# A change to a kernel

A Trainium2 kernel in Tile. Each change is traced through the code before it is run; then its result is given, and at the end why.

## The inputs

From the reference program:

~~~python
D_MODEL = 1024
BATCH = 1
SEQ = 256
DEPTH = 2
GRID_W = 64
CTX_LEN = 256
HEAD_DIM = 64
N_MIXERS = 4
GROUP_W = D_MODEL // N_MIXERS
ROPE_THETA = 10000.0
EPS = 1e-6
NEG_INF = -1e30
SWA_HEADS = GROUP_W // HEAD_DIM
SWA_KV_HEADS = SWA_HEADS // 2
SWA_WINDOW = 128
SWA_BLOCK = 128
GDN_HEADS = GROUP_W // HEAD_DIM
GDN_DK = HEAD_DIM
GDN_DV = HEAD_DIM
GDN_CONV = 5
GDN_CHUNK = 64
MLA_HEADS = GROUP_W // HEAD_DIM
MLA_Q_RANK = D_MODEL // 4
MLA_KV_RANK = D_MODEL // 8
MLA_NOPE = HEAD_DIM
MLA_ROPE = HEAD_DIM // 2
MLA_V = HEAD_DIM
MLA_BLOCK = 128
RET_HEADS = GROUP_W // HEAD_DIM
RET_DK = HEAD_DIM
RET_DV = HEAD_DIM
RET_CHUNK = 64
D_FF = 7 * D_MODEL // 2
N_EXPERTS = 8
TOP_K = 2
D_IN = sum(PROJ_SIZES)
kernel_name = 'hybrid_parallel_head_diffusion_trunk'
~~~

The reference program's inputs, by name, type and shape:

~~~text
x: float32 [1, 256, 1024]
c: float32 [1, 1024]
ctx: float32 [1, 256, 1024]
c_ctx: float32 [1024]
w_mod: float32 [2, 1024, 6144]
b_mod: float32 [2, 6144]
norm1: float32 [2, 1024]
norm2: float32 [2, 1024]
w_in: float32 [2, 1024, 2992]
w_out: float32 [2, 1024, 1024]
swa_sink: float32 [2, 4]
gdn_conv: float32 [2, 5, 768]
gdn_a_log: float32 [2, 2, 4]
gdn_dt_bias: float32 [2, 2, 4]
gdn_norm: float32 [2, 64]
mla_q_norm: float32 [2, 256]
mla_kv_norm: float32 [2, 128]
mla_w_q_up: float32 [2, 256, 384]
mla_w_kv_up: float32 [2, 128, 512]
ret_log_decay: float32 [2, 2, 4]
ret_norm: float32 [2, 256]
ffn_w_gate: float32 [1, 1024, 3584]
ffn_w_up: float32 [1, 1024, 3584]
ffn_w_down: float32 [1, 3584, 1024]
moe_router: float32 [1, 1024, 8]
moe_w_gate: float32 [1, 8, 1024, 3584]
moe_w_up: float32 [1, 8, 1024, 3584]
moe_w_down: float32 [1, 8, 3584, 1024]
final_norm: float32 [1024]
~~~

## The kernel

This version passes the check below. Parts that the changes do not touch are left out, as marked.

~~~python
from contextlib import ExitStack
import numpy as np
import concourse.bacc
import concourse.bass as bass
import concourse.bass_utils
import concourse.tile as tile
from concourse import mybir
from concourse._compat import with_exitstack
F32 = mybir.dt.float32
F32R = mybir.dt.float32r
I32 = mybir.dt.int32
AF = mybir.ActivationFunctionType
OP = mybir.AluOpType
AX = mybir.AxisListType
PSUM = bass.MemoryType.PSUM
D = 1024
KD = 8
# ... lines 18 to 25 left out
ROWN = sum(n for _, n in ROWS)
COLS = (("norm1", 8), ("norm2", 8), ("b_mod", 48), ("mla_q_norm", 2), ("mla_kv_norm", 1), ("gdn_conv", 30))
COLN = sum(n for _, n in COLS)
CST = (("ident", 128), ("tri_f", 128), ("tri_r", 128), ("neg_f", 128), ("neg_r", 128), ("lv_f", 128),
# ... lines 30 to 32 left out
CSTN = sum(n for _, n in CST)
CST2N = sum(n for _, n in CST2)
def shape_constants():
    i = np.arange(128)
    row, col = i[:, None], i[None, :]
    c = {}
    c["ident"] = row == col
    c["tri_f"] = row <= col
    c["tri_r"] = row >= col
    c["strict"] = row < col
    c["neg_f"] = np.where(col >= row, 0.0, NEG)
    c["neg_r"] = np.where(col <= row, 0.0, NEG)
    lf, lr = [], []
    for s in LV:
        cc = np.arange(64)
        b = cc // s
        lf.append((row >= 2 * s * b + s) & (row < 2 * s * (b + 1)))
        lr.append((row >= 2 * s * b) & (row < 2 * s * b + s))
# ... lines 51 to 64 left out
    return np.ascontiguousarray(np.concatenate([c[n] for n, _ in CST + CST2], 1).astype(np.float32))
def bc(ap, pos, n):
    a = list(ap.ap)
    a.insert(pos, [0, n])
    return bass.AP(tensor=ap.tensor, offset=ap.offset, ap=a)
@with_exitstack
def tile_backbone(ctx: ExitStack, tc: tile.TileContext, x, ctxs, cT, w_mod, w_in, w_out, w_q_up, w_kv_up,
                  fg, fu, fd, router, mg, mu, md, rows, cols, cst, fnorm, out, dbg=None):
    nc = tc.nc
    V, S, T, G = nc.vector, nc.scalar, nc.tensor, nc.gpsimd
    dbg = dbg or {}
    cp = ctx.enter_context(tc.tile_pool(name="cp", bufs=1))
    ct = cp.tile([128, KD, 2], F32, name="ct")
    nc.sync.dma_start(ct, cT)
    cs = cp.tile([128, CSTN], F32, name="cs")
    C = {}
# ... lines 81 to 84 left out
    ident = C["ident"]
    rw = cp.tile([128, 2, ROWN], F32, name="rw")
    cl = cp.tile([128, 2, COLN], F32, name="cl")
    R, CL = [{}, {}], [{}, {}]
    for l in range(2):
# ... lines 90 to 94 left out
        for n, w in COLS:
            CL[l][n] = cl[:, l, o:o + w]
            o += w
    ones = cp.tile([128, 128], F32, name="ones")
    V.memset(ones, 1.0)
    sp = ctx.enter_context(tc.tile_pool(name="sp", bufs=2))
    hp = ctx.enter_context(tc.tile_pool(name="hp", bufs=1))
    px = ctx.enter_context(ExitStack())
    raw = px.enter_context(tc.tile_pool(name="raw", bufs=5))
    spl = px.enter_context(tc.tile_pool(name="spl", bufs=3))
    up = px.enter_context(tc.tile_pool(name="up", bufs=1))
    pp = px.enter_context(tc.tile_pool(name="pp", bufs=1, space=PSUM))
    lp = px.enter_context(tc.tile_pool(name="lp", bufs=1))
    kp = px.enter_context(tc.tile_pool(name="kp", bufs=1))
    mp = px.enter_context(tc.tile_pool(name="mp", bufs=1))
    class Thread:
        def __init__(self, psum, sbuf):
            self.psum, self.sbuf = psum, sbuf
        def ps(self, name="acc"):
            return pp.tile([128, 512], F32, name=name, tag=self.psum[0], bufs=self.psum[1])
        def sh(self, name, n=512, dtype=F32):
            pool = mp if self in GT else lp
            return pool.tile([128, 512], dtype, name=name, tag=self.sbuf[0], bufs=self.sbuf[1])[:, :n]
    ST = Thread(("acc", 4), ("sw", 7))
# ... lines 119 to 121 left out
    def small(th, n, name):
        return sp.tile([128, n], F32, name=name, tag=f"{th.sbuf[0]}s{n}", bufs=6 if n == 32 else 10 if n < 16 else 14)
    short, ps, pa = ST.sh, ST.ps, ST.ps
    def soon():
        return tc.high_priority(offset=6000)
    def hv(ap, h=4):
        return ap.rearrange("p (h d) -> p h d", h=h)
    def rsq(th, src, n):
        y = small(th, n, "rsq_y")
        t = small(th, n, "rsq_t")
        V.tensor_scalar(y.bitcast(I32), src.bitcast(I32), 1, None, op0=OP.logical_shift_right)
        V.tensor_scalar(y.bitcast(I32), y.bitcast(I32), -1, 0x5F3759DF, op0=OP.mult, op1=OP.add)
        for _ in range(3):
# ... lines 135 to 137 left out
        return y
    def mm3(o_ap, lhs, rhs, start, stop, skip=False):
        lh, ll = lhs
        rh, rl = rhs
        T.matmul(o_ap, lh, rh, start=start, stop=False, skip_group_check=skip)
        T.matmul(o_ap, lh, rl, start=False, stop=False, skip_group_check=skip)
        T.matmul(o_ap, ll, rh, start=False, stop=stop, skip_group_check=skip)
    def slabs(w2d, nk, ranges, r0=0):
        for a in range(0, nk, 2):
            r = raw.tile([128, 2, 512], F32, name="raw", tag="raw")
            w = 0
            for c0, c1 in ranges:
                nc.sync.dma_start(r[:, :, w:w + c1 - c0], w2d[r0 + a * 128:r0 + a * 128 + 256, c0:c1].rearrange(
                    "(k p) c -> p k c", p=128))
                w += c1 - c0
            for j in range(2):
                hi = spl.tile([128, 512], F32R, name="hi", tag="hi")
                lo = spl.tile([128, 512], F32R, name="lo", tag="lo")
                with soon():
# ... lines 157 to 162 stand in the diff
            nc.sync.dma_start(r.rearrange("p a (b c) -> p (a b) c", c=256),
                              w2d[a * 128:a * 128 + 512, c0:c0 + 256].rearrange("(k p) c -> p k c", p=128))
            for j in range(2):
                hi = spl.tile([128, 512], F32R, name="hi", tag="hi")
                lo = spl.tile([128, 512], F32R, name="lo", tag="lo")
                with soon():
# ... lines 169 to 182 stand in the diff
            o = (k % 2) * 256
            return tuple(x[:, o + a.start:o + a.stop] for x in self.t[k // 2])
    def silu2(dst, src, n):
        th = ST.sh("th", n)
        S.activation(th, src, AF.Tanh, scale=0.5)
        V.scalar_tensor_tensor(dst, th, 1.0, src, op0=OP.add, op1=OP.mult)
    dp_ = ctx.enter_context(tc.tile_pool(name="dp", bufs=1, space=bass.MemoryType.DRAM))
    gated = dp_.tile([8, 128], F32, name="gated")
    def dram(t, pat, off=0):
        t = t[:, :]
        return bass.AP(tensor=t.tensor, offset=t.offset + off, ap=[list(p) for p in pat])
    H = {}
    for s in "cx":
        for t in range(2):
            H[s, t] = hp.tile([128, D], F32, name=f"h_{s}{t}")
    def load_stream(s):
        for t in range(2):
            nc.sync.dma_start(H[s, t], (x if s == "x" else ctxs)[t * 128:(t + 1) * 128, :])
    sct = cp.tile([128, KD, 32], F32, name="sct")
    V.memset(sct, 0.0)
    th0 = cp.tile([128, KD, 2], F32, name="th0")
    S.activation(th0, ct, AF.Tanh, scale=0.5)
# ... lines 205 to 237 stand in the diff
    def gate_rows(scratch, col, factor, p, rr, dst):
        c = small(ST, 8, "gcol")
        V.tensor_scalar(c, col, factor, None, op0=OP.mult)
        T.transpose(p[0:8, 0:128], c, ident)
# ... lines 242 to 249 stand in the diff
        with soon():
            tmp = short("rtmp")
            V.tensor_tensor(tmp, p, gt[:, cc], op=OP.mult)
            V.tensor_tensor(H[s, t][:, cc], H[s, t][:, cc], tmp, op=OP.add)
    def norm_rows(s):
        ss = small(ST, 4, "ss")
        for t in range(2):
            for n in range(2):
                junk = NT.sh("junk")
                S.activation(junk, H[s, t][:, n * 512:(n + 1) * 512], AF.Square,
                             accum_out=ss[:, n * 2 + t:n * 2 + t + 1])
        ms = small(ST, 2, "ms")
        V.tensor_tensor(ms, ss[:, 0:2], ss[:, 2:4], op=OP.add)
        V.tensor_scalar(ms, ms, 1.0 / D, EPS, op0=OP.mult, op1=OP.add)
        return rsq(ST, ms, 2)
    def scale_col(l, nm, kind, s):
        scl = small(ST, 8, "scl")
        for a in (slice(0, 4), slice(4, 8)):
            V.scalar_tensor_tensor(scl[:, a], modcol(l, kind, s)[:, a], 1.0, CL[l][nm][:, a], op0=OP.add, op1=OP.mult)
        return scl
# ... lines 270 to 275 stand in the diff
        U = Parts()
        for k2 in range(4):
            hn = NT.sh("hn")
            for t in range(2):
                V.tensor_scalar(hn[:, t * 256:(t + 1) * 256], H[s, t][:, k2 * 256:(k2 + 1) * 256], r[:, t:t + 1], None,
                                op0=OP.mult)
            p = ps("utp")
            for j in range(2):
                for t in range(2):
                    T.transpose(p[:, j * 256 + t * 128:j * 256 + t * 128 + 128],
                                hn[:, t * 256 + j * 128:t * 256 + (j + 1) * 128], ident)
            for j in range(2):
                k = 2 * k2 + j
                V.tensor_scalar(p[:, j * 256:(j + 1) * 256], p[:, j * 256:(j + 1) * 256], scl[:, k:k + 1],
                                sh[:, k:k + 1], op0=OP.mult, op1=OP.add)
            U.add(p)
        return U
    def rope(src, nh, t, kind, th=None):
        wd = 16 if kind == "h" else 8
        cos = C["cos_" + kind][:, t * 4 * wd:(t + 1) * 4 * wd]
        sin = C["sin_" + kind][:, t * 4 * wd:(t + 1) * 4 * wd]
# ... lines 297 to 301 left out
        V.tensor_tensor(t1, src, bc(cos, 1, nh), op=OP.mult)
        t2v = t2.rearrange("p (h a b w) -> p h a b w", h=nh, b=2, w=wd)
        snv = sin.rearrange("p (a b w) -> p a b w", b=2, w=wd)
        for b in range(2):
            V.tensor_tensor(t2v[:, :, :, b, :], sv[:, :, :, 1 - b, :], bc(snv[:, :, b, :], 1, nh), op=OP.mult)
        return t1, hv(t2, nh)
    MIX = {}
    def put_mix(s, t, k0):
        if (s, t) not in MIX:
            MIX[s, t] = lp.tile([128, D], F32, name="mix", tag=f"mix{t}")
        return MIX[s, t][:, k0 * 128:k0 * 128 + 256]
    def attend(th, tp, s, t, score_fn, nk, v_fn, scale, sink, k0):
# ... lines 314 to 316 left out
        o = put_mix(s, t, k0)
        for h in range(4):
# ... lines 319 to 322 left out
            if sink is not None:
# ... lines 324 to 328 left out
            if sink is not None:
# ... lines 330 to 334 left out
            pt = tp.ps("pt")
            for kt in range(nk // 128):
                T.transpose(pt[:, kt * 128:(kt + 1) * 128], p[:, kt * 128:(kt + 1) * 128], ident)
# ... lines 338 to 345 left out
    def swa_in(s, full):
# ... lines 347 to 353 left out
        def use(t, src):
            ka = slice((off + t) * 128, (off + t + 1) * 128)
            if not full:
# ... lines 357 to 359 left out
                p = ps("qkt")
                T.transpose(p[:, 0:128], k, ident)
# ... lines 362 to 374 left out
            p = ps("qkt")
            for j in range(3):
                T.transpose(p[:, j * 128:(j + 1) * 128], qk[:, j * 128:(j + 1) * 128], ident)
# ... lines 378 to 380 left out
    def swa(th, tp, l, s):
# ... lines 382 to 385 left out
        for t in range(2):
            def score(h, t=t):
                g, r = divmod(h, 2)
                p = th.ps("sca")
# ... lines 390 to 398 left out
    def mla_in(l, s, full, c0):
# ... lines 400 to 407 left out
        def load():
            W["kv"] = raw.tile([128, 2, 512], F32, name="wkv", tag="raw")[:, 0]
            nc.sync.dma_start(W["kv"], w_kv_up[l])
            if full:
                W["q"] = raw.tile([128, 2, 512], F32, name="wq", tag="raw")[:, :, 0:384]
# ... lines 413 to 420 left out
        def prep(t, src):
# ... lines 422 to 439 left out
            if s == "x":
                t1, t2 = rope(hv(kr, 1), 1, t, "m", AT)
                V.tensor_tensor(kk[:, :, 64:96], bc(t1[:, 0], 1, 4), bc(t2[:, 0], 1, 4), op=OP.add)
            else:
                V.tensor_copy(kk[:, :, 64:96], bc(kr, 1, 4))
            p = AT.ps("cnt")
            T.transpose(p[:, 256:384], cn[:, 256:384], ident)
            if full:
                for j in range(2):
                    T.transpose(p[:, j * 128:(j + 1) * 128], cn[:, j * 128:(j + 1) * 128], ident)
            cT_ = AT.sh("cT", 384)
            S.mul(cT_[:, 256:384], p[:, 256:384], CL[l]["mla_kv_norm"])
            if full:
                for j in range(2):
                    S.mul(cT_[:, j * 128:(j + 1) * 128], p[:, j * 128:(j + 1) * 128], CL[l]["mla_q_norm"][:, j:j + 1])
            pkv = AT.ps("pkv")
# ... lines 456 to 459 left out
            pk = AT.ps("pk")
            for h in range(4):
                T.transpose(pk[:96, h * 128:(h + 1) * 128], kk[:, h, :], ident)
# ... lines 463 to 465 left out
            pq = AT.ps("pq")
# ... lines 467 to 476 left out
            pq2 = AT.ps("pq2")
            for h in range(4):
                T.transpose(pq2[:96, h * 128:(h + 1) * 128], qq[:, h, :], ident)
            S.copy(STC["qT"][:, :, t * 128:(t + 1) * 128], hv(pq2[:96]))
        return use
    def mla(th, tp, s):
        qT, kT, vm = STC["qT"], STC["kT"], STC["v"]
        nk = 512 if s == "x" else 256
        for t in range(2):
            def score(h, t=t):
                p = th.ps("scm")
# ... lines 488 to 491 left out
    def ret_tables(l):
# ... lines 493 to 497 left out
        TL = mp.tile([128, 4, 384], F32, name="TL", tag="TL")
# ... lines 499 to 508 left out
        dk = mp.tile([128, 2, 4, 2], F32, name="dk", tag="dk")
        dq = mp.tile([128, 2, 4, 2], F32, name="dq", tag="dq")
        lgv = lg.rearrange("p (f h) -> p h f", f=2)
        for dst, (b0, m0), (b1, m1) in ((dk, (255, -1), (0, 1)), (dq, (1, 1), (256, -1))):
# ... lines 513 to 518 left out
            for t in range(2):
                V.tensor_tensor(dst[:, t], lgv, bc(exv[:, t], 1, 4), op=OP.mult)
            S.activation(dst, dst, AF.Exp)
        V.tensor_scalar(dk, dk, 0.125, None, op0=OP.mult)
        STD.update(TL=TL, dk=dk, dq=dq)
    def ret_in(s, full):
        if full:
            STD["kT"] = mp.tile([128, 2, 256], F32, name="kTr", tag="kTr")
            STD["v"] = mp.tile([128, 2, 256], F32, name="vret", tag="vret")
        if s == "c":
            STD["pS"] = AT.ps("retS")
            STD["S"] = mp.tile([128, 2, 128], F32, name="rS", tag="rS")
        def use(t, src):
# ... lines 532 to 537 left out
            if full:
                S.copy(STD["v"][:, t], src[:, 256:512])
                p = ps("krt")
                for j in range(2):
                    T.transpose(p[:, j * 128:(j + 1) * 128], k[:, j * 128:(j + 1) * 128], ident)
                S.copy(STD["kT"][:, :, t * 128:(t + 1) * 128], hv(p[:, 0:256], 2))
            if s == "c":
                dv = short("dv").rearrange("p (h f d) -> p h f d", h=4, f=2)
                for f in range(2):
                    V.tensor_tensor(dv[:, :, f, :], hv(src[:, 256:512]), bc(STD["dk"][:, t, :, f], 2, 64), op=OP.mult)
                for h in range(4):
                    j, b = divmod(h, 2)
                    T.matmul(STD["pS"][b * 64:b * 64 + 64, j * 128:(j + 1) * 128], k[:, h * 64:(h + 1) * 64],
                             dv[:, h].rearrange("p f d -> p (f d)"), start=t == 0 and j == 0, stop=t == 1,
                             skip_group_check=True)
# ... lines 553 to 555 left out
    def ret_qg(s):
        STD["qT"] = mp.tile([128, 2, 256], F32, name="qTr", tag="qTr")
        STD["g"] = mp.tile([128, 2, 256], F32, name="gr", tag="gr")
        def use(t, src):
# ... lines 560 to 566 left out
            p = ps("qrt")
            for j in range(2):
                T.transpose(p[:, j * 128:(j + 1) * 128], q[:, j * 128:(j + 1) * 128], ident)
# ... lines 570 to 574 left out
        V.scalar_tensor_tensor(hv(dst), hv(g), 0.5, normrow, op0=OP.mult, op1=OP.mult)
    def ret(th, s):
        qT, kT, v = STD["qT"], STD["kT"], STD["v"]
        po = th.ps("reto")
        for kt in range(2):
            pp = []
            for b in range(2):
                pb = th.ps("retsc")
# ... lines 583 to 589 left out
            for t in range(2):
                for h in range(4):
                    j, b = divmod(h, 2)
                    T.matmul(po[:, t * 256 + h * 64:t * 256 + h * 64 + 64],
                             pp[b][:, j * 256 + t * 128:j * 256 + t * 128 + 128], v[:, kt, h * 64:(h + 1) * 64],
                             start=kt == 0 and t == 0 and h == 0, stop=kt == 1, skip_group_check=True)
# ... lines 596 to 598 left out
        if s == "x":
            for t in range(2):
                d = th.sh("inter").rearrange("p (b j f d) -> p b j f d", b=2, j=2, f=2)
                for b in range(2):
                    pi = th.ps("retx")
# ... lines 604 to 607 left out
                    V.tensor_tensor(d[:, b], pi[:, 0:256].rearrange("p (j f d) -> p j f d", j=2, f=2),
                                    bc(STD["dq"][:, t, b::2, :], 3, 64), op=OP.mult)
# ... lines 610 to 615 left out
        V.tensor_reduce(mu, hv(src, 8), axis=AX.X, op=OP.add)
        V.tensor_scalar(mu, mu, 1.0 / 64, None, op0=OP.mult)
        V.tensor_tensor(ov, hv(src, 8), bc(mu, 2, 64), op=OP.subtract)
        gn_out(th, s, oc, STD["g"], 6)
    def gn_out(th, s, oc, g, k0):
# ... lines 621 to 624 left out
        V.tensor_reduce(var, hv(sq, 8), axis=AX.X, op=OP.add)
        V.tensor_scalar(var, var, 1.0 / 64, EPS, op0=OP.mult, op1=OP.add)
        r = rsq(th, var, 8)
        V.tensor_tensor(ov, ov, bc(r, 2, 64), op=OP.mult)
        for t in range(2):
            V.tensor_tensor(put_mix(s, t, k0), oc[:, t * 256:(t + 1) * 256], g[:, t], op=OP.mult)
    def layer_rows(l):
        STD["rn"] = hv(R[l]["ret_norm"])
        STB["gn"] = bc(R[l]["gdn_norm"], 1, 4)
        ea = mp.tile([128, 16], F32, name="ea", tag="ea")
# ... lines 635 to 637 left out
    STB = {}
# ... lines 639 to 646 left out
    DIRS = (("tri_f", "neg_f", "lv_f"), ("tri_r", "neg_r", "lv_r"))
    def conv(l, sq, f, src):
        cv = CL[l]["gdn_conv"][:, f * 5:f * 5 + 5]
# ... lines 650 to 656 left out
    def gdn_gate(l, s, full):
        STB["ab"] = mp.tile([128, 2, 16], F32, name="ab", tag="ab")
        if full:
            STB["g"] = mp.tile([128, 2, 256], F32, name="gg", tag="gg")
# ... lines 661 to 669 left out
    def gdn_decay(l):
# ... lines 671 to 680 left out
        V.tensor_scalar(w, e, 2.0, None, op0=OP.add)
        V.reciprocal(w, w)
        V.tensor_tensor(w, w, e, op=OP.mult)
        w2 = small(GT[0], 16, "w2")
        V.tensor_tensor(w2, w, w, op=OP.mult)
# ... lines 686 to 689 left out
        V.scalar_tensor_tensor(pl, pl, 1.0, w, op0=OP.add, op1=OP.mult)
        g = mp.tile([128, 2, 2, 4], F32, name="gdec", tag="gdec")
        zp = small(GT[0], 16, "zp")
        V.tensor_scalar(zp, zz, 0.0, None, op0=OP.max)
        V.scalar_tensor_tensor(zp, pl, 2.0, zp, op0=OP.mult, op1=OP.add)
        V.scalar_tensor_tensor(g.rearrange("p d t h -> p (d t h)"), zp, -1.0, STB["ea"], op0=OP.mult, op1=OP.mult)
        be = mp.tile([128, 16], F32, name="be", tag="be")
        S.activation(be, bb, AF.Exp, scale=-1.0)
        V.tensor_scalar(be, be, 1.0, None, op0=OP.add)
        V.reciprocal(be, be)
        pr = GT[1].ps("grow")
# ... lines 701 to 706 left out
        pc = GT[0].ps("gcum")
# ... lines 708 to 711 left out
        gc = mp.tile([128, 16], F32, name="gc", tag="gc")
        V.tensor_copy(gc, pc[:, 0:16])
        el = mp.tile([128, 16], F32, name="el", tag="el")
        V.tensor_tensor(el, pc[:, 16:32], gc, op=OP.subtract)
        S.activation(el, el, AF.Exp)
        eg = mp.tile([128, 16], F32, name="eg", tag="eg")
        S.activation(eg, gc, AF.Exp)
        neg = mp.tile([128, 16], F32, name="neg", tag="neg")
# ... lines 720 to 722 left out
        et2 = mp.tile([128, 2, 2, 2], F32, name="et2", tag="et2")
# ... lines 724 to 729 left out
        for t in range(2):
            for d in range(2):
                ET = mp.tile([128, 512], F32, name="ET", tag=f"ET{d}", bufs=2)
                DQ.dma_start(ET, dram(rowd, [[0, 128], [1, 512]], (d * 2 + t) * 512))
                ET = hv(ET)
                for h in range(4):
                    V.scalar_tensor_tensor(ET[:, h], ET[:, h], gcv[:, t, d, h:h + 1], C[DIRS[d][1]], op0=OP.subtract,
                                           op1=OP.min)
                S.activation(ET, ET, AF.Exp)
                ETs[t, d] = ET
        STB.update(ET=ETs, be=be, el=el, eg=eg, neg=neg, et2=et2)
    def gdn(l, s, full):
        sq = STB["sq"]
        kv = mp.tile([128, 2, 512], F32, name="kvt", tag="kvt")
        ss = small(GT[0], 16, "gss")
        for t in range(2):
            jk = GT[t].sh("jk")
            pk = GT[t].ps("kvp")
            for f in range(2, 6):
                T.transpose(pk[:, (f - 2) * 128:(f - 1) * 128], sq[:, f, t * 128:(t + 1) * 128], ident)
# ... lines 750 to 752 left out
            if full:
                pq = GT[t].ps("qp")
                for f in range(2):
                    T.transpose(pq[:, f * 128:(f + 1) * 128], sq[:, f, t * 128:(t + 1) * 128], ident)
# ... lines 757 to 765 left out
        if full:
            rq = mp.tile([128, 8], F32, name="rq", tag="rq")
            V.tensor_scalar(rq, rr[:, 0:8], 0.125, None, op0=OP.mult)
        bp = mp.tile([128, 2, 2, 4], F32, name="bp", tag="bp")
        rk2 = small(GT[0], 8, "rk2")
        V.tensor_tensor(rk2, rk, rk, op=OP.mult)
        V.tensor_tensor(bp, STB["be"].rearrange("p (t d h) -> p t d h", t=2, d=2), bc(hv(rk2, 2), 2, 2), op=OP.mult)
        bpe = mp.tile([128, 2, 2, 4], F32, name="bpe", tag="bpe")
        V.tensor_tensor(bpe, bp, dth(STB["el"]), op=OP.mult)
        egv, negv, et2, att = dth(STB["eg"]), dth(STB["neg"]), STB["et2"], STB["ET"]
        for t in range(2):
            V.tensor_tensor(hv(kv[:, t, 256:512]), hv(kv[:, t, 256:512]), bc(irk[:, t * 4:t * 4 + 4], 2, 64), op=OP.mult)
        vr = [hv(kv[:, t, 256:512]) for t in range(2)]
        sysA = {}
        for t in range(2):
            ts_ = slice(t * 128, t * 128 + 128)
            for d in range(2):
                sysA[t, d] = hv(mp.tile([128, 512], F32, name="A", tag=f"A{d}", bufs=2))
            for b in range(2):
                gq = GT[t].ps("gq")
# ... lines 786 to 792 left out
                for d in range(2):
                    ET = att[t, d]
                    for j in range(2):
                        h = 2 * j + b
                        V.scalar_tensor_tensor(sysA[t, d][:, h], ET[:, h], bp[:, t, d, h:h + 1],
                                               gq[:, j * 256:j * 256 + 128], op0=OP.mult, op1=OP.mult)
                    if full:
                        V.tensor_tensor(ET[:, b::2, :], ET[:, b::2, :], hv(gq, 2)[:, :, 128:256], op=OP.mult)
            for d in range(2):
                DQ.dma_start(mats(sysd, d * 2 + t), sysA[t, d])
        def gh(d, n):
            return mp.tile([128, 256], F32, name=n, tag=f"gh{d}", bufs=3)
# ... lines 805 to 814 left out
        for j in range(15):
            n, m = 15 - j, j + 1
            V.tensor_tensor(tv[:, 0:n, 0:m], bc(Bv[:, j, j + 1:16], 2, m), bc(Xv[:, j, 0:m], 1, n), op=OP.mult)
# ... lines 818 to 823 left out
        def inverse(t, d, rs_):
            A, lv, q = sysA[t, d], C[DIRS[d][2]], d * 2 + t
            DT = rs_.big("DT")
            DD = rs_.big("DD")
            DT, DD = hv(DT), hv(DD)
            DQ.dma_start(DD, mats(invd, q))
            DQ.dma_start(DT, mats(invt, q))
            for li, sz in enumerate(LV):
                o_ = 0 if d == 0 else sz
                dv = DD.rearrange("p h (n w) -> p h n w", w=2 * sz)[:, :, :, o_:o_ + sz]
                p1 = rs_.ps("inv1")
                for h in range(4):
                    T.matmul(p1[:, h * 64:(h + 1) * 64], A[:, h], dv[:, h], start=True, stop=True)
                t1 = hv(rs_.half("t1"))
                V.tensor_tensor(t1, hv(p1[:, 0:256]), bc(lv[:, li * 64:(li + 1) * 64], 1, 4), op=OP.mult)
                p2 = rs_.ps("inv2")
                for h in range(4):
                    T.matmul(p2[:, h * 64:(h + 1) * 64], DT[:, h], t1[:, h], start=True, stop=True)
                V.tensor_tensor(dv, dv, p2[:, 0:256].rearrange("p (h n w) -> p h n w", h=4, w=sz), op=OP.subtract)
                pt = rs_.ps("dtr")
                for h in range(4):
                    T.transpose(pt[:, h * 128:(h + 1) * 128], DD[:, h], ident)
                S.copy(DT.rearrange("p h c -> p (h c)"), pt)
            r0, r1 = (slice(0, 64), slice(64, 128))[::1 if d == 0 else -1]
            p1 = rs_.ps("top1")
            for h in range(4):
                T.matmul(p1[r1, h * 64:(h + 1) * 64], A[r0, h, r1], DD[r0, h, r0], start=True, stop=True,
                         skip_group_check=True)
            t1 = hv(rs_.half("t2"))
            S.mul(t1[r1], hv(p1[r1, 0:256]), -1.0)
            p2 = rs_.ps("top2")
            for h in range(4):
                T.matmul(p2[r0, h * 64:(h + 1) * 64], t1[r1, h], DT[r1, h, r1], start=True, stop=True,
                         skip_group_check=True)
            S.copy(DT[r0, :, r1], hv(p2[r0, 0:256]))
            return DT
        oacc = mp.tile([128, 2, 256], F32, name="oacc", tag="oacc") if full else None
        touched = set()
        def scan(step, d, DT, at, rs_):
            t = step if d == 0 else 1 - step
            ts_ = slice(t * 128, t * 128 + 128)
            st = STB.get(("s", d)) if not (s == "c" and step == 0) else None
            if st is not None:
                rv = hv(rs_.half("rv"))
                qs = hv(rs_.half("qs")) if full else None
                kq = rs_.ps("kq")
                for j in range(2):
                    T.matmul(kq[:, j * 128:j * 128 + 128], sq[:, 2 + j, ts_], st[:, j], start=True, stop=True)
                    if full:
                        T.matmul(kq[:, 256 + j * 128:384 + j * 128], sq[:, j, ts_], st[:, j], start=True, stop=True)
# ... lines 874 to 876 left out
                if full:
                    V.tensor_tensor(qs, hv(kq[:, 256:512]), bc(egv[:, t, d], 2, 64), op=OP.mult)
            else:
                rv = vr[t]
            py = rs_.ps("py")
            for h in range(4):
                T.matmul(py[:, h * 64:(h + 1) * 64], DT[:, h], rv[:, h], start=True, stop=True)
            pyv = hv(py[:, 0:256])
            vke = hv(rs_.half("vke"))
            V.tensor_tensor(vke, pyv, bc(bpe[:, t, d], 2, 64), op=OP.mult)
            if full:
                vk = hv(rs_.half("vk"))
                V.tensor_tensor(vk, pyv, bc(bp[:, t, d], 2, 64), op=OP.mult)
            if not (s == "x" and step == 1):
                pd = rs_.ps("pd")
                for h in range(4):
                    j, b = divmod(h, 2)
                    T.matmul(pd[b * 64:b * 64 + 64, j * 64:j * 64 + 64], kv[:, t, h * 64:(h + 1) * 64], vke[:, h],
                             start=True, stop=True, skip_group_check=True)
                ns = STATE[d][0]
                STATE[d].reverse()
                for b in range(2):
                    q = slice(b * 64, b * 64 + 64)
                    if st is None:
                        V.tensor_copy(ns[q, :, q], hv(pd[q, 0:128], 2))
                        continue
                    for j in range(2):
                        V.scalar_tensor_tensor(ns[q, j, q], st[q, j, q], et2[q, t, d, j:j + 1],
                                               pd[q, j * 64:(j + 1) * 64], op0=OP.mult, op1=OP.add)
                STB["s", d] = ns
            if full:
                po = rs_.ps("go")
# ... lines 909 to 911 left out
                if st is not None:
# ... lines 913 to 920 left out
        class Res:
            pass
        def res(d):
            r_ = Res()
            r_.ps = GT[d].ps
            r_.big = lambda n: mp.tile([128, 512], F32, name=n, tag=f"{n}{d}")
            r_.half = lambda n: gh(d, n)
            return r_
        for step in range(2):
            for d in range(2):
                t = step if d == 0 else 1 - step
                rs_ = res(d)
                DT = inverse(t, d, rs_)
                scan(step, d, DT, att[t, d], rs_)
        if full:
            of = oacc.rearrange("p t c -> p (t c)")
            V.tensor_tensor(hv(of, 8), hv(of, 8), bc(rq, 2, 64), op=OP.mult)
            gn_out(GT[0], s, of, STB["g"], 2)
    def proj(l, s, order):
        with soon():
            U = ut(l, 0, s)
        w = w_in[l]
        later = []
        def tok(ranges, use):
            width = sum(b - a for a, b in ranges)
            p2 = [pa() for _ in range(2)]
            for k, wh, wl in slabs(w, KD, ranges):
                for t in range(2):
                    a = slice(t * 128, t * 128 + 128)
                    mm3(p2[t][:, :width], U.get(k, a), (wh, wl), k == 0, k == KD - 1)
            for t in range(2):
                with soon():
                    nxt = use(t, p2[t])
                if nxt:
                    later.append(nxt)
# ... lines 956 to 963 stand in the diff
            b = [pa() for _ in range((nf + 1) // 2)]
            for k, wh, wl in slabs(w, KD, [(512 + f0 * 128, 512 + (f0 + nf) * 128)]):
                for f in range(nf):
                    a = slice(f * 128, f * 128 + 128)
                    mm3(b[f // 2][:, (f % 2) * 256:(f % 2) * 256 + 256], (wh[:, a], wl[:, a]),
                        U.get(k), k == 0 and f % 2 == 0, k == KD - 1, skip=True)
# ... lines 970 to 987 stand in the diff
            yield
            tok([(2224, 2736)], ret_in(s, False))
            tok([(1808, 1968)], mla_in(l, s, False, 0))
            tok([(256, 512)], swa_in(s, False))
# ... lines 992 to 1003 stand in the diff
                for t in range(2):
                    T.transpose(p[:, j * 256 + t * 128:j * 256 + t * 128 + 128],
                                MIX[s, t][:, (2 * k2 + j) * 128:(2 * k2 + j + 1) * 128], ident)
            U.add(p)
        del MIX[s, 0], MIX[s, 1]
        for n in range(2):
            p2 = [pa() for _ in range(2)]
            for k, wh, wl in slabs(w_out[l], KD, [(n * 512, n * 512 + 512)]):
                for t in range(2):
                    a = slice(t * 128, t * 128 + 128)
                    mm3(p2[t], U.get(k, a), (wh, wl), k == 0, k == KD - 1)
            for t in range(2):
                add_residual(s, t, slice(n * 512, n * 512 + 512), p2[t], gt)
    def ffn(l, s):
        with soon():
            gt = gate_tile(l, 5, s, 0.5)
            U = ut(l, 1, s)
        for gq in range(FF // 512):
            pg = [pa() for _ in range(2)]
            for k, wh, wl in slabs(fg, KD, [(gq * 512, gq * 512 + 512)]):
                for f in range(4):
                    a = slice(f * 128, f * 128 + 128)
                    mm3(pg[f // 2][:, (f % 2) * 256:(f % 2) * 256 + 256], (wh[:, a], wl[:, a]),
                        U.get(k), k == 0 and f % 2 == 0, k == KD - 1, skip=True)
            hh, hl = [], []
            for i in range(2):
                with soon():
                    t1 = short("fs")
                    silu2(t1, pg[i], 512)
                pu = pa()
                for k, wh, wl in halfslabs(fu, KD, gq * 512 + i * 256):
                    for f in range(2):
                        a = slice(f * 128, f * 128 + 128)
                        mm3(pu[:, f * 256:f * 256 + 256], (wh[:, a], wl[:, a]), U.get(k), k == 0 and f == 0,
                            k == KD - 1, skip=True)
                with soon():
                    V.tensor_tensor(t1, t1, pu, op=OP.mult)
                    hh.append(ST.sh("hh", 512, F32R))
                    hl.append(ST.sh("hl", 512, F32R))
                    tsplit(hh[i], hl[i], t1)
            for n in range(2):
                p2 = [pa() for _ in range(2)]
                for k, wh, wl in slabs(fd, 4, [(n * 512, n * 512 + 512)], r0=gq * 512):
                    for t in range(2):
                        a = slice((k % 2) * 256 + t * 128, (k % 2) * 256 + t * 128 + 128)
# ... lines 1049 to 1055 stand in the diff
                nc.sync.dma_start(dbg[name][t * 128:(t + 1) * 128], H[s, t])
    def tapM(name, s):
        if name in dbg:
            for t in range(2):
                nc.sync.dma_start(dbg[name][t * 128:(t + 1) * 128], MIX[s, t])
    def first_loads():
        nc.sync.dma_start(cs, cst[:, 0:CSTN])
        nc.sync.dma_start(cl, cols)
        load_stream("c")
        STN["c"] = norm_rows("c")
    nc.sync.dma_start(rw, bass.AP(tensor=rows.tensor, offset=rows.offset, ap=[[0, 128], [ROWN, 2], [1, ROWN]]))
    layer_rows(0)
    ret_tables(0)
    mod(0, [0, 2, 1, 3], first_loads)
    zero = short("zero")
    V.memset(zero, 0.0)
    for t in (invd, invt):
        for w in range(4):
            nc.sync.dma_start(t[:, w * 512:(w + 1) * 512], zero)
        nc.sync.dma_start(t[:, 2048:2064], zero[:, 0:16])
    STATE = [[mp.tile([128, 2, 128], F32, name=f"st{d}{i}", tag=f"st{d}{i}") for i in range(2)] for d in range(2)]
    for d in range(2):
# ... lines 1078 to 1084 stand in the diff
    ret(AT, "c")
    mla(AT, AT, "c")
    swa(AT, AT, 0, "c")
# ... lines 1088 to 1114 stand in the diff
    g = proj(1, "x", "gra")
    next(g)
    with soon():
        gdn(1, "x", True)
# ... lines 1119 to 1130 stand in the diff
    er2 = ctx.enter_context(tc.tile_pool(name="er2", bufs=2, side="right", reuse_waits="tile"))
    es_ = ctx.enter_context(tc.tile_pool(name="es", bufs=7, reuse_waits="tile"))
    ew = ctx.enter_context(tc.tile_pool(name="ew", bufs=6, reuse_waits="tile"))
    eg = ctx.enter_context(tc.tile_pool(name="eg", bufs=2, reuse_waits="tile"))
    pgu = ctx.enter_context(tc.tile_pool(name="pgu", bufs=4, space=PSUM, reuse_waits="tile"))
    pdn = ctx.enter_context(tc.tile_pool(name="pdn", bufs=2, space=PSUM, reuse_waits="tile"))
    ptr = ctx.enter_context(tc.tile_pool(name="ptr", bufs=2, space=PSUM, reuse_waits="tile"))
    def pt_(name):
        return ptr.tile([128, 512], F32, name=name, tag="tr")
    def pg_(name):
        return pgu.tile([128, 512], F32, name=name, tag="gu")
    def sh_(name):
        return ew.tile([128, 512], F32, name=name, tag="w")
    def norm_rows2():
        ss = small(ST, 4, "ss")
        for t in range(2):
            for n in range(2):
                S.activation(sh_("junk"), H["x", t][:, n * 512:(n + 1) * 512], AF.Square,
                             accum_out=ss[:, n * 2 + t:n * 2 + t + 1])
        ms = small(ST, 2, "ms")
        V.tensor_tensor(ms, ss[:, 0:2], ss[:, 2:4], op=OP.add)
        V.tensor_scalar(ms, ms, 1.0 / D, EPS, op0=OP.mult, op1=OP.add)
# ... lines 1153 to 1160 left out
    hn = [ep.tile([128, D], F32, name=f"hn{t}", tag=f"hn{t}") for t in range(2)]
# ... lines 1162 to 1164 left out
    V.scalar_tensor_tensor(scl, modcol(1, 4, "x"), 1.0, CL[1]["norm2"], op0=OP.add, op1=OP.mult)
    shf = modcol(1, 3, "x")
    rt = ep.tile([128, KD, NE], F32, name="rt", tag="rt")
    nc.sync.dma_start(rt, router.rearrange("(k p) e -> p k e", p=128))
    plg = pg_("plg")
    for k2 in range(4):
        p = pt_("utp")
        for j in range(2):
            for t in range(2):
                T.transpose(p[:, j * 256 + t * 128:j * 256 + t * 128 + 128],
                            hn[t][:, (2 * k2 + j) * 128:(2 * k2 + j + 1) * 128], ident)
# ... lines 1176 to 1180 left out
        for j in range(2):
            k = 2 * k2 + j
            for t in range(2):
                T.matmul(plg[:, t * 8:t * 8 + 8], u[:, j * 256 + t * 128:j * 256 + t * 128 + 128], rt[:, k, :],
                         start=k == 0 and t == 0, stop=k == KD - 1, skip_group_check=True)
# ... lines 1186 to 1193 left out
    for i in range(2):
        m = col2(f"top{i}")
        V.tensor_reduce(m, cur, axis=AX.X, op=OP.max)
        q = e3(f"eq{i}")
        V.tensor_tensor(q, cur, bc(m, 2, NE), op=OP.is_equal)
        V.tensor_tensor(q, q, bc(C["rev8"], 1, 2), op=OP.mult)
        f = col2(f"first{i}")
        V.tensor_reduce(f, q, axis=AX.X, op=OP.max)
        oh = e3(f"hot{i}")
        V.tensor_tensor(oh, bc(C["rev8"], 1, 2), bc(f, 2, NE), op=OP.is_equal)
# ... lines 1204 to 1210 left out
    V.tensor_tensor(dl, top[1], top[0], op=OP.subtract)
    S.activation(dl, dl, AF.Exp)
    g1 = col2("g1")
    V.tensor_scalar(g1, dl, 1.0, None, op0=OP.add)
    V.reciprocal(g1, g1)
    V.tensor_scalar(g1, g1, 0.5, None, op0=OP.mult)
    g2 = col2("g2")
    V.tensor_tensor(g2, g1, dl, op=OP.mult)
    sel, cw, tm = e3("selx"), e3("cw"), e3("cwt")
    V.tensor_tensor(sel, hot[0], hot[1], op=OP.add)
    V.tensor_tensor(cw, hot[0], bc(g1, 2, NE), op=OP.mult)
    V.tensor_tensor(tm, hot[1], bc(g2, 2, NE), op=OP.mult)
    V.tensor_tensor(cw, cw, tm, op=OP.add)
# ... lines 1224 to 1234 left out
    V.tensor_scalar(flag, mxc, 128.0, None, op0=OP.is_gt)
    fa = [ep.tile([128, D], F32, name=f"fa{t}", tag=f"fa{t}") for t in range(2)]
    nslab = [0]
    def wsl(w2d, r0, c0):
# ... lines 1239 to 1243 left out
        for j in range(4):
            hi = es_.tile([128, 512], F32R, name="ehi", tag="ehi")
            lo = es_.tile([128, 512], F32R, name="elo", tag="elo")
            S.copy(hi, rr_[:, j])
            V.tensor_tensor(lo, rr_[:, j], hi.bitcast(F32), op=OP.subtract)
            yield j, hi, lo
    def gather(e, rnd):
# ... lines 1251 to 1259 left out
        hi = eg.tile([128, KD, 128], F32R, name="xhi", tag="xhi")
        lo = eg.tile([128, KD, 128], F32R, name="xlo", tag="xlo")
        for k4 in range(2):
# ... lines 1263 to 1273 left out
            tsplit(hi[:, k4 * 4:k4 * 4 + 4].rearrange("p k c -> p (k c)"),
                   lo[:, k4 * 4:k4 * 4 + 4].rearrange("p k c -> p (k c)"), u)
        pt = pt_("oht")
        for t in range(2):
            T.transpose(pt[:, t * 128:(t + 1) * 128], oh[:, t * 128:(t + 1) * 128], ident)
        ohT = eg.tile([128, 256], F32, name="ohT", tag="ohT")
        S.copy(ohT, pt[:, 0:256])
        return hi, lo, ohT
    def part(xs, w, e, f):
        hi, lo = xs[:2]
        p = pg_("gu")
        for a in range(2):
            for j, wh, wl in wsl(w[e], a * 512, f * 512):
                k = a * 4 + j
                mm3(p, (hi[:, k], lo[:, k]), (wh, wl), k == 0, k == KD - 1)
# ... lines 1289 to 1296 left out
    def turn(th):
        with soon():
            pt = pt_("eht")
            for j in range(4):
                T.transpose(pt[:, j * 128:(j + 1) * 128], th[:, j * 128:(j + 1) * 128], ident)
            hh = eg.tile([128, 4, 128], F32R, name="ehh", tag="ehh")
            hl = eg.tile([128, 4, 128], F32R, name="ehl", tag="ehl")
            tsplit(hh.rearrange("p k c -> p (k c)"), hl.rearrange("p k c -> p (k c)"), pt)
        return hh, hl
    NF = FF // 512
    def down(pdo, h2, e, f):
        hh, hl = h2
        for n in range(2):
            for j, wh, wl in wsl(md[e], f * 512, n * 512):
                mm3(pdo[n], (hh[:, j], hl[:, j]), (wh, wl), f == 0 and j == 0, f == NF - 1 and j == 3)
    def scatter(pdo, ohT, e, first):
        y = eg.tile([128, D], F32, name="y", tag="y")
# ... lines 1314 to 1325 left out
        prev, nxt, acc = None, gather(0, rnd), None
# ... lines 1327 to 1339 left out
    def finish(prev, h2, acc, rnd):
        _, e, f, ohT = prev
        if f == 0:
            acc = [pdn.tile([128, 512], F32, name="pd", tag="pd") for _ in range(2)]
# ... lines 1344 to 1347 left out
    gt = ep.tile([128, D], F32, name="g2t", tag="g2t")
    gate_rows(gated, modcol(1, 5, "x"), 1.0, pt_("gatep"), sh_("gate8")[0:8, 0:128], gt)
# ... lines 1350 to 1353 left out
    for t in range(2):
        V.tensor_tensor(fa[t], fa[t], gt, op=OP.mult)
        V.tensor_tensor(H["x", t], H["x", t], fa[t], op=OP.add)
    fn = eg.tile([128, D], F32, name="fn", tag="y")
    nc.sync.dma_start(fn, bass.AP(tensor=fnorm.tensor, offset=fnorm.offset, ap=[[0, 128], [1, D]]))
# ... lines 1359 to 1362 left out
def layout(**inp):
# ... lines 1364 to 1369 left out
    for k, n in (("w_mod", "w_mod"), ("w_in", "w_in"), ("w_out", "w_out"), ("w_q_up", "mla_w_q_up"),
# ... lines 1371 to 1386 left out
def kernel(**inputs):
    arrays = layout(**inputs)
    nc = concourse.bacc.Bacc("TRN2", target_bir_lowering=False, num_devices=1)
    ins = [nc.dram_tensor(f"{k}_dram", a.shape, mybir.dt.from_np(a.dtype), kind="ExternalInput").ap()
           for k, a in arrays.items()]
    o = nc.dram_tensor("out_0_dram", (256, D), F32, kind="ExternalOutput").ap()
# ... lines 1393 to 1396 left out
    return np.asarray(r.results[0]["out_0_dram"]).reshape(1, 256, D)
~~~

## The check

Each version is built for the chip and then run in the instruction-level simulator with its race detector on. The run must end, and the outputs must be finite and agree with the reference within bounds. A version can fail by a data race, a semaphore race, a deadlock, NaN or inf, wrong values, a read of memory that it has not written, or a refusal by the build. The simulator fills memory that was never written with NaN and refuses most reads of bytes that still belong to an earlier tile. Tile gives a tile its slot at its first write; tiles of one tag take their slots in the order in which the code first writes them, while other ready work may be reordered; a deadlock over slots is found when the kernel is built. The race detector takes semaphore waits and drains, with what follows from them, as order. Queue order serves between TensorE's matmuls and transposes, except in the row-tile case below; on another engine it does not order a compute instruction's write after an earlier compute instruction's read, whatever the distance. It also counts as data races, when nothing orders them, two engines on one PSUM bank and 32-partition quadrant, reads included; two matmuls from different row tiles of one tiling mode into one bank and quadrant; and two Pool instructions in which different Q7 cores both read or both write the same 16 partitions, the cores being counted from each operand's start partition. A wait on an engine's compute instruction covers its earlier compute instructions. Most reads of SBUF or PSUM bytes last written under another tensor's name are refused, padding included.

## Change 1, to the kernel above

~~~diff
--- before.py
+++ after.py
@@ -157,6 +157,7 @@
                     S.copy(hi[:, :w], r[:, j, :w])
                     V.tensor_tensor(lo[:, :w], r[:, j, :w], hi[:, :w].bitcast(F32), op=OP.subtract)
                 yield a + j, hi[:, :w], lo[:, :w]
+            tick()
     def halfslabs(w2d, nk, c0):
         for a in range(0, nk, 4):
             r = raw.tile([128, 2, 512], F32, name="raw", tag="raw")
@@ -169,14 +170,20 @@
                     tsplit(hi, lo, r[:, j])
                 for i in range(2):
                     yield a + j * 2 + i, hi[:, i * 256:i * 256 + 256], lo[:, i * 256:i * 256 + 256]
+            tick()
     def tsplit(dst_hi, dst_lo, src):
         S.copy(dst_hi, src)
         V.tensor_tensor(dst_lo, src, dst_hi.bitcast(F32), op=OP.subtract)
     class Parts:
-        def __init__(self):
-            self.t = []
+        def __init__(self, apart=False):
+            self.t, self.apart = [], apart
+        def tile(self, n):
+            i = len(self.t)
+            if self.apart:
+                return mp.tile([128, 512], F32R, name=f"u{n}", tag=f"{'A' if n == 'h' else 'ET'}{i % 2}", bufs=2)
+            return up.tile([128, 512], F32R, name=f"u{n}", tag=f"u{n}{i}")
         def add(self, src):
-            hi, lo = (up.tile([128, 512], F32R, name=f"u{n}", tag=f"u{n}{len(self.t)}") for n in "hl")
+            hi, lo = self.tile("h"), self.tile("l")
             tsplit(hi, lo, src)
             self.t.append((hi, lo))
         def get(self, k, a=slice(0, 256)):
@@ -205,33 +212,52 @@
     V.scalar_tensor_tensor(th0, th0, 1.0, ct, op0=OP.add, op1=OP.mult)
     V.tensor_scalar(sct[:, :, 0:2], th0, 0.5, None, op0=OP.mult)
     MOD = [cp.tile([128, 48, 2], F32, name=f"mod{l}") for l in range(2)]
-    def mod(l, chunks, then=None):
+    def mod_part(l, n, a, p, k0, k1):
+        r = raw.tile([128, 2, 512], F32, name="raw", tag="raw")
+        nc.sync.dma_start(r, w_mod[l, a * 256:(a + 1) * 256, n * 512:(n + 1) * 512].rearrange(
+            "(k p) c -> p k c", p=128))
+        for j in range(2):
+            k = a * 2 + j
+            for g in range(4):
+                T.matmul(p[32 * g:32 * g + 32, 0:128], sct[:, k, :], r[:, j, g * 128:(g + 1) * 128],
+                         start=k == k0, stop=k == k1, skip_group_check=True)
+    def mod_out(l, n, row):
+        q = ps("modc")
+        T.transpose(q[:, 0:128], row, ident)
+        V.tensor_tensor(MOD[l][:, 4 * n:4 * n + 4, :], hv(q[:, 0:128])[:, :, 0:2],
+                        bc(CL[l]["b_mod"][:, 4 * n:4 * n + 4], 2, 2), op=OP.add)
+    def mod(l, chunks, then):
         for n in chunks:
             p = pa("modp")
             for a in range(4):
-                r = raw.tile([128, 2, 512], F32, name="raw", tag="raw")
-                nc.sync.dma_start(r, w_mod[l, a * 256:(a + 1) * 256, n * 512:(n + 1) * 512].rearrange(
-                    "(k p) c -> p k c", p=128))
-                for j in range(2):
-                    k = a * 2 + j
-                    for g in range(4):
-                        T.matmul(p[32 * g:32 * g + 32, 0:128], sct[:, k, :], r[:, j, g * 128:(g + 1) * 128],
-                                 start=k == 0, stop=k == KD - 1, skip_group_check=True)
-            if then:
+                mod_part(l, n, a, p, 0, KD - 1)
+            if n == chunks[0]:
                 then()
-                then = None
             row = short("modrow", 128)
             S.copy(row, p[:, 0:128])
-            q = ps("modc")
-            T.transpose(q[:, 0:128], row, ident)
-            V.tensor_tensor(MOD[l][:, 4 * n:4 * n + 4, :], hv(q[:, 0:128])[:, :, 0:2],
-                            bc(CL[l]["b_mod"][:, 4 * n:4 * n + 4], 2, 2), op=OP.add)
-    FILL = []
-    def fill(n=1):
-        for _ in range(n):
-            f = FILL.pop(0) if FILL else None
-            if f:
-                mod(*f)
+            mod_out(l, n, row)
+    mrow = cp.tile([128, 128], F32, name="mrow")
+    def mod_step(l, n, a):
+        p = pa("modp")
+        mod_part(l, n, a, p, 2 * a, 2 * a + 1)
+        if a == 0:
+            V.tensor_copy(mrow, p[:, 0:128])
+        else:
+            V.tensor_tensor(mrow, mrow, p[:, 0:128], op=OP.add)
+        if a == 3:
+            mod_out(l, n, mrow)
+    class Fill:
+        steps, every, n = [], 1, 0
+    def put_fill(l, chunks, every):
+        Fill.steps += [(l, n, a) for n in chunks for a in range(4)]
+        Fill.every, Fill.n = every, 0
+    def tick():
+        Fill.n += 1
+        if Fill.steps and Fill.n % Fill.every == 0:
+            mod_step(*Fill.steps.pop(0))
+    def need_mod(l, n):
+        while any(st[0] == l and st[1] <= n for st in Fill.steps):
+            mod_step(*Fill.steps.pop(0))
     SI = {"x": 0, "c": 1}
     def modcol(l, kind, s):
         return MOD[l][:, kind * 8:kind * 8 + 8, SI[s]]
@@ -242,8 +268,9 @@
         V.tensor_copy(rr, p[0:8, 0:128])
         nc.sync.dma_start(scratch[:, :], rr)
         nc.sync.dma_start(dst, dram(scratch, [[0, 128], [1, D]]))
-    def gate_tile(l, kind, s, factor):
-        g = lp.tile([128, D], F32, name="gate", tag="gate")
+    def gate_tile(l, kind, s, factor, apart=False):
+        need_mod(l, 2 * kind + 1)
+        g = (mp if apart else lp).tile([128, D], F32, name="gate", tag="kvt" if apart else "gate")
         gate_rows(gated, modcol(l, kind, s), factor, ps("gatep"), short("gate8", 128)[0:8], g)
         return g
     def add_residual(s, t, cc, p, gt):
@@ -270,6 +297,7 @@
     STN = {}
     def ut(l, which, s):
         nm, ksh, ksc = (("norm1", 0, 1), ("norm2", 3, 4))[which]
+        need_mod(l, 2 * ksc + 1)
         r = STN.pop(s) if s in STN else norm_rows(s)
         scl = scale_col(l, nm, ksc, s)
         sh = modcol(l, ksh, s)
@@ -956,8 +984,6 @@
             for f in later:
                 f()
             later.clear()
-            if l == 0:
-                fill()
         def feat(f0, nf):
             if f0 == 2:
                 STB["sq"] = mp.tile([128, 6, 256], F32, name="sqkv", tag="sqkv")
@@ -970,18 +996,20 @@
             for f in range(nf):
                 with soon():
                     conv(l, STB["sq"], f0 + f, b[f // 2][:, (f % 2) * 256:(f % 2) * 256 + 256])
-            if l == 0:
-                fill()
         def gdn_groups():
             tok([(1280, 1552)], gdn_gate(l, s, True))
             feat(2, 4)
             feat(0, 2)
+            yield
         def ret_groups():
             tok([(2224, 2736)], ret_in(s, True))
             tok([(1968, 2224), (2736, 2992)], ret_qg(s))
+            yield
         def att_groups():
             tok([(1552, 1968)], mla_in(l, s, True, 256))
+            yield
             tok([(0, 512)], swa_in(s, True))
+            yield
         def short_groups():
             tok([(1536, 1552)], gdn_gate(l, s, False))
             feat(2, 4)
@@ -992,12 +1020,11 @@
             yield
         def groups():
             for g in order:
-                {"g": gdn_groups, "r": ret_groups, "a": att_groups}[g]()
-                yield
+                yield from {"g": gdn_groups, "r": ret_groups, "a": att_groups}[g]()
         return groups() if order else short_groups()
     def outproj(l, s, gt=None):
-        gt = gt or gate_tile(l, 2, s, 1.0)
-        U = Parts()
+        U = Parts(gt is None)
+        gt = gt or gate_tile(l, 2, s, 1.0, True)
         for k2 in range(4):
             p = ps("mixt")
             for j in range(2):
@@ -1049,7 +1076,7 @@
                         mm3(p2[t], (hh[k // 2][:, a], hl[k // 2][:, a]), (wh, wl), k == 0, k == 3)
                 for t in range(2):
                     add_residual(s, t, slice(n * 512, n * 512 + 512), p2[t], gt)
-            fill()
+            yield
     def tapT(name, s):
         if name in dbg:
             for t in range(2):
@@ -1078,7 +1105,8 @@
         for i in range(2):
             V.memset(STATE[d][i], 0.0)
     g = proj(0, "c", "gra")
-    FILL.extend(i for n in range(4, 12) for i in (None, (0, [n])))
+    next(g)
+    put_fill(0, range(4, 12), 1)
     for _ in g:
         pass
     gdn(0, "c", True)
@@ -1088,27 +1116,33 @@
     tapM("m_c0", "c")
     load_stream("x")
     g = proj(0, "x", "rga")
+    for _ in range(3):
+        next(g)
+    outproj(0, "c")
     for _ in g:
         pass
-    outproj(0, "c")
-    while FILL:
-        fill()
-    FILL.extend((1, [n]) for n in range(12))
     gdn(0, "x", True)
     ret(AT, "x")
     mla(AT, AT, "x")
     swa(AT, AT, 0, "x")
     tapM("m_x0", "x")
-    ffn(0, "c")
+    need_mod(0, 11)
+    put_fill(1, range(12), 3)
+    g = ffn(0, "c")
+    for _ in range(5):
+        next(g)
+    outproj(0, "x")
+    for _ in g:
+        pass
     tapT("h_c0", "c")
     with soon():
         layer_rows(1)
         ret_tables(1)
-    outproj(0, "x")
+    for _ in ffn(0, "x"):
+        pass
     for _ in proj(1, "c", ""):
         pass
     gdn(1, "c", False)
-    ffn(0, "x")
     tapT("h_x0", "x")
     if "stop0" in dbg:
         return
@@ -1119,12 +1153,14 @@
     next(g)
     ret(AT, "x")
     gt = gate_tile(1, 2, "x", 1.0)
-    next(g)
+    for _ in g:
+        pass
     swa(ST, AT, 1, "x")
     mla(ST, AT, "x")
     tapM("m_x1", "x")
     outproj(1, "x", gt)
     tapT("h_x1", "x")
+    need_mod(1, 11)
     px.close()
     ep = ctx.enter_context(tc.tile_pool(name="ep", bufs=1, reuse_waits="tile"))
     er = ctx.enter_context(tc.tile_pool(name="er", bufs=8, side="right", reuse_waits="tile"))
~~~

### Trace

1. Hunks in order.
- `slabs` and `halfslabs` call `tick()` after each raw slab.
- `Parts(apart)` may put hi in mp tags `A0/A1` and lo in `ET0/ET1` (bufs=2) instead of `up`.
- `mod` is split into `mod_part`, `mod_out`, `mod_step`. New tile `mrow` is in cp, 512 bytes per partition. `Fill`, `put_fill`, `tick` and `need_mod` replace `FILL`.
- `gate_tile(apart)` uses mp tag `kvt`. `gate_tile` and `ut` call `need_mod`.
- The `fill()` calls are removed. The groups become generators with finer yields, and `att_groups` has two.
- `outproj` builds `Parts(gt is None)` and an apart gate.
- `ffn` yields after each of its groups.
- The main order changes. `outproj(0,"c")` runs after three `next(g)` of `proj(0,"x","rga")`, and `outproj(0,"x")` runs after five groups of `ffn(0,"c")`. `ffn(0,"x")` moves before `proj(1,"c")`, and `need_mod(1,11)` stands before `px.close()`.

2. Are the modulation values complete when read? `mod(0,[0,2,1,3],..)` covers chunks 0 to 3, so kinds 0 and 1. `gate_tile(0,2,..)` needs chunks 4 and 5 and calls `need_mod(l, 5)`. `ut(l,1,..)` calls `need_mod(l, 9)`, covering kinds 3 and 4, and gate kind 5 calls `need_mod(l, 11)`. Layer 1 is queued by `put_fill(1, range(12), 3)` after `need_mod(0, 11)`, its first `ut` needs chunk 3, and the MoE reads follow `need_mod(1,11)`. Steps pop in order, so the loop in `need_mod` ends. This closes.

3. Does `mrow` add up rightly? Steps for chunk n are a=0,1,2,3 in sequence. Step a runs k=2a and 2a+1 with start at `k0` and stop at `k1`, each `g` writing its own quadrant of `p`. At a=0 `V.tensor_copy(mrow, p[:, 0:128])` writes all 128 columns, and a=1..3 add with one PSUM input, which VectorE allows. At a=3 the transpose reads a full `mrow`. The next a=0 write waits for that transpose by Tile's tracking. The sum matches the old eight-term group apart from fp32 grouping. Closed.

4. Can the four `acc` buffers lock up with ticks inside? In `tok`, `p2` holds two; `modp` and `modc` make four. In `feat(2,4)`, `b` holds two, so again four. In `ffn` at i=0, `pg[0]` is read by `silu2` before `pu`, so `pg[1]`, `pu`, `modp`, `modc` are live: four. First writes follow code order. `modp` is freed by the `mrow` operation and `modc` by `MOD`'s write, neither of which needs the open matmul group. An accumulating pair in one bank is not mixed with `modp`, since each tile has a whole bank. Closed.

5. `raw` has five slots. `tick()` stands after the slab's two `j` yields, so its tile has been consumed by code earlier in order. `mod_part` takes one slot and releases it after eight matmuls. The tile `W["kv"]` and its companion hold two at most. No circular need is printed.

6. Apart gate: `kvt` is [128,2,512] fp32, 4096 bytes, and the gate is [128,1024] fp32, 4096 bytes. For `outproj(0,"c")` the previous holder is the `kv` of `gdn(0,"c")`, complete earlier; the next is the `kv` of `gdn(0,"x")`, later. For `outproj(0,"x")` the previous holder is `gdn(0,"x")`. Order is sound. `up` cannot serve here because the suspended proj or ffn holds its `U`, so the apart pools avoid that conflict.

7. Are `A` and `ET` free at `outproj(0,"x")`? `gdn(0,"x")` stands before `ffn(0,"c")` and finishes reading `sysA` and `ET`. `Parts` adds i=0..3, taking two of each of A0, A1, ET0, ET1. The next decay is in or after `proj(1,"c")`, after the outproj. This closes.

8. Are they free at `outproj(0,"c")`? Trips of the generator with "rga": the first `next` runs `ret_groups`, the second runs `gdn_groups` (`gdn_gate(0,"x",True)`, `feat(2,4)`, `feat(0,2)`), the third runs `mla_in`. Then `outproj(0,"c")` takes the slots. `gdn(0,"x")` is still to come.

9. Who writes `ET`? `gdn_decay` does: `ET = mp.tile([128, 512], F32, name="ET", tag=f"ET{d}", bufs=2)`, for t=0,1 and d=0,1, filling both slots of ET0 and ET1, and `STB.update(ET=ETs, ...)`. `gdn` takes them as `att = STB["ET"]`. No printed main line calls `gdn_decay`, and the main sequence is printed around both proj and gdn. The call is therefore in lines left out, either in `gdn_gate`'s body or inside `gdn`. `gdn_gate(l, s, full)` carries `l`, and `tok` has the deferral `nxt = use(t, p2[t])` with `later.append(nxt)`. `gdn` also carries `l` with no printed use. The printed lines favour the gate, since `gdn`'s gaps before it reads `STB["ET"]` fall amid its norm work, but they do not settle it.

10. If the decay runs in `gdn_groups`, the slots stand thus. ET0 holds ET(t0,d0) and ET(t1,d0), ET1 the two for d1, all live until `gdn(0,"x")` reads them in its `sysA` products and `scan`. `outproj(0,"c")` then does `S.copy(dst_hi, src)` into `uh` in A0, whose previous tiles from `gdn(0,"c")` are finished, and next needs a slot of ET0 for `ul`. That waits for the release of ET(t0,d0), hence for `gdn(0,"x")`. There `sysA[0,0]` is a tile of tag A0, first written after `uh0` and `uh2` in code order, so it needs one of them released. Their release needs the `mm3` products in `outproj`, which read `ul`. So `ul` waits for gdn, gdn for A0, and A0 for `ul`: a closed cycle on every schedule. Reordering cannot help, as first writes within a tag keep code order.

11. If the decay runs inside `gdn`, the first ET write of layer 0 "x" follows `outproj` and the slots are free; nothing else there conflicts.

12. Other places. `MIX["c",t]` is deleted in `outproj(0,"c")` before `gdn(0,"x")` makes the "x" mix. `layer_rows(1)` and `ret_tables(1)` follow the last layer-0 mixers. `ffn` has 7 groups, so five `next` calls are valid. The gate DRAM tile `gated` is reused through tiles, ordered by Tile. `for _ in g` after the second group of layer 1 finishes both attention yields. SBUF grows by 512 bytes; the total cannot be formed.

13. Weighing. Modulation, PSUM and gate placement close. The one serious suspect is the sharing of `ET` and `A` by `outproj(0,"c")` while the "x" decay may already hold ET. The likelier reading puts `gdn_decay` behind `gdn_gate`, and then the build finds a slot cycle. The call line is left out, so some chance of a pass remains.

Verdict before the run: it deadlocks (chance of passing: 36 in 100).

### Result

The version deadlocked.

~~~text
DeadlockException: Deadlock detected!
Tile qp_4196 (needed by I-4197, InstMatmult from kernel.py::784) is waiting for a slot of tag 'g0' of pool 'pp' (bufs=1); all of that tag's slots are held by kvp_4188.
Tile qp_4210 (needed by I-4211, InstMatmult from kernel.py::784) is waiting for a slot of tag 'g1' of pool 'pp' (bufs=1); all of that tag's slots are held by kvp_4202.
Tile hi_3906 (needed by I-3908, InstTensorCopy from kernel.py::157) is waiting for a slot of tag 'hi' (without tag= or offset=, a tile's tag is its name) of pool 'spl' (bufs=3); all of that tag's slots are held by hi_3874, hi_3884, hi_3896.
Tile ul_3840 (needed by I-3842, InstTensorTensor from kernel.py::176) is waiting for a slot of tag 'ET0' of pool 'mp' (bufs=2); all of that tag's slots are held by ET_3237, ET_3251.
Tile acc_3870 (needed by I-3878, InstMatmult from kernel.py::142) is waiting for a slot of tag 'acc' (without tag= or offset=, a tile's tag is its name) of pool 'pp' (bufs=4); all of that tag's slots are held by mixt_3834, mixt_3843, mixt_3852, mixt_3861.
Tile ul_3849 (needed by I-3851, InstTensorTensor from kernel.py::176) is waiting for a slot of tag 'ET1' of pool 'mp' (bufs=2); all of that tag's slots are held by ET_3244, ET_3258.
Tile kvt_4185 (needed by I-4193, InstTensorCopy from kernel.py::778) is waiting for a slot of tag 'kvt' (without tag= or offset=, a tile's tag is its name) of pool 'mp' (bufs=1); all of that tag's slots are held by gate_3825.
Tile raw_4012 (needed by I-4013, InstDMACopy from kernel.py::150) is waiting for a slot of tag 'raw' (without tag= or offset=, a tile's tag is its name) of pool 'raw' (bufs=5); all of that tag's slots are held by raw_3894, raw_3916, raw_3938, raw_3968, raw_3990.
If the tiles on a line above must be live at the same time, raise bufs= for their tag or give some of them another tag.
  line 1429, in kernel: with tile.TileContext(nc) as tc:
~~~

## Trying a fix

Step 10 found this cycle's wait on `ET0`. `ul_3840` waits for `ET0`, held by `ET_3237` and `ET_3251`; `ul_3849` waits for `ET1` likewise; `kvt_4185` waits behind `gate_3825`. The `range(3)` advance sets it off; `outproj(0, "c")` must precede `gdn_groups`, so one `next(g)` suffices.

~~~diff
--- before.py
+++ after.py
@@ -1117,6 +1117,5 @@
     load_stream("x")
     g = proj(0, "x", "rga")
-    for _ in range(3):
-        next(g)
+    next(g)
     outproj(0, "c")
     for _ in g:
~~~

After one `next(g)` only `ret_groups` has run, so the borrowed `A`, `ET` and `kvt` slots have only holders from layer 0 "c", whose last uses stand earlier. The "x" decay then waits for `outproj`, which needs nothing from it. The suspended projection keeps its `up` tiles and no open `acc` tile. The later `outproj(0, "x")` follows `gdn(0, "x")`, so it has no such cycle. The SBUF total with `mrow` and faults the deadlock hid remain the risk, a modest one. Chance of passing: 83 in 100.

The patched version passed the check.

The pass confirms that running `outproj(0, "c")` after one `next(g)` ends the deadlock and that the SBUF total fits; the patched version was not run on a chip. The patch cures the fault. It gives up doing this work between the later groups of the projection. "`outproj(0, "c")` must precede `gdn_groups`" holds only while `ul` stays in `ET0` and `ET1`. The printed code shows no second place to mend.

## Why change 1 failed

The check's text gives the rule: a tile gets its slot at its first write, in code order within a tag. Unless the tag has slots free for the borrower, or they come free without the borrower finishing, it is therefore safe to borrow only if no tile in it still waits for a reader that stands later in the code and needs the borrower to finish.

Before the change, `Parts` used only the `up` pool and the gate only `lp`, and `outproj(0, "c")` stood after the whole projection. It waited for no decay tile, whatever the decay already held.

The message closes the loop through `kvt`: `gdn` cannot write its `kv` before the gate of `outproj` is released, and `add_residual` releases it only after the products that read `ul`. The waits on `acc`, `hi`, `raw`, `g0` and `g1` are likely consequences.

On a chip. The build stops while the instructions are being ordered, so no program exists and nothing reaches a chip.

The trace in hindsight. Steps 9 and 10 decided it: the "x" decay holds both slots of `ET0` when `ul` asks for one. The call of `gdn_decay` was left out, and step 9 inferred its place. The message shows the decay's tiles already holding their slots when `outproj` asks, so step 11's alternative falls away.

Step 6 is false in "Order is sound": `gdn(0, "x")` waits for the gate in `kvt`, so that placement is a link of the reported cycle. Step 13 repeats the slip where it says that gate placement closes. Step 10 closed the loop through `A0` instead. The printed code supports that link, but the message names no `A` wait.

The patched version keeps the gate in `kvt` and the parts in `A` and `ET`. They are harmless there once `outproj(0, "c")` stands before the "x" decay.

To carry over. When work is moved between a suspended producer and its later consumer and borrows that consumer's tags, list the tiles already written and still unread at that point. Then check that no borrowed tag must wait for a reader standing later in the code, while that reader waits for tiles of the moved work.
